# A change to a kernel

A Trainium2 kernel in raw Bass. Each change is traced through the code before it is run; then its result is given, and at the end why.

## The inputs

From the reference program:

~~~python
D_MODEL = 1024
BATCH = 1
SEQ = 256
DEPTH = 2
GRID_W = 64
CTX_LEN = 256
N_MIXERS = 3
EXPAND = 2
E_WIDTH = EXPAND * D_MODEL
HEAD_DIM = 128
N_Q_HEADS = E_WIDTH // HEAD_DIM
N_KV_HEADS = max(1, N_Q_HEADS // 4)
Q_PER_KV = N_Q_HEADS // N_KV_HEADS
KV_WIDTH = N_KV_HEADS * HEAD_DIM
WINDOW = 128
ATTN_BLOCK = 128
ROPE_THETA = 10000.0
S5_GROUP = 16
S5_GROUPS = E_WIDTH // S5_GROUP
S5_STATE = 64
S5_CHUNK = 128
HG_HEAD_DIM = 128
HG_HEADS = E_WIDTH // HG_HEAD_DIM
HG_CHUNK = 64
ATTN_IN = 2 * E_WIDTH + 2 * KV_WIDTH
S5_IN = 2 * E_WIDTH
HG_IN = 5 * E_WIDTH
NORM_EPS = 1e-5
NEG_INF = -1e30
HEAD_DIM_2 = 64
ATT_WIDTH = D_MODEL // 2
ML_WIDTH = D_MODEL // 4
POOL_WIDTH = D_MODEL - ATT_WIDTH - ML_WIDTH
MIX_WIDTH = ATT_WIDTH + ML_WIDTH + POOL_WIDTH
ATT_HEADS = ATT_WIDTH // HEAD_DIM_2
ATT_KV_HEADS = ATT_HEADS // 4
KV_WIDTH_2 = ATT_KV_HEADS * HEAD_DIM_2
ML_HEADS = ML_WIDTH // HEAD_DIM_2
POOL_WINDOWS = (2, 4, 8, 16)
POOL_GROUPS = len(POOL_WINDOWS)
CHUNK = 128
def setup_inputs(seed=0):
    out = dict(first_inputs(seed))
    for name, value in second_inputs(seed + 1).items():
        if name != "x":
            out[name + "_2"] = value
    return out
def setup_inputs(seed=0):
    import zlib
    import numpy as np
    out = dict(_drawn_inputs(seed))
    spreads = {}
    factors = {'ctx': 8.0,
     'c_ctx': 4.889,
     'ada_b': 8.0,
     'attn_w_in': 2.894,
     'attn_sink': 8.0,
     's5_w_in': 4.371,
     's5_lam_re': 64.0,
     's5_lam_im': 64.0,
     's5_log_step': 64.0,
     's5_b_re': 64.0,
     's5_b_im': 64.0,
     's5_c_re': 64.0,
     's5_c_im': 64.0,
     's5_d': 4.801,
     's5_glu_w': 8.0,
     's5_glu_b': 8.0,
     'norm_mix_2': 3.134,
     'q_norm_2': 8.0,
     'k_norm_2': 8.0,
     'ml_norm_2': 8.0,
     'pool_scale_2': 2.8,
     'norm_ffn_2': 2.759}
    for name, (base, spread) in spreads.items():
        noise = np.random.default_rng([zlib.crc32(name.encode()), seed]).standard_normal(out[name].shape)
        drawn = base * np.exp(spread * noise) if base else spread * noise
        out[name] = jnp.asarray(drawn.astype(out[name].dtype))
    for name, factor in factors.items():
        out[name] = (out[name] * factor).astype(out[name].dtype)
    return out
~~~

## The kernel

This version passes the check below. Parts that the changes do not touch are left out, as marked.

~~~python
import math
from contextlib import ExitStack
import concourse.bass as bass
from concourse import mybir
F32 = mybir.dt.float32
ALU = mybir.AluOpType
ACT = mybir.ActivationFunctionType
AX_X = mybir.AxisListType.X
MUL, ADD, SUB, MAX, MIN = ALU.mult, ALU.add, ALU.subtract, ALU.max, ALU.min
class Engine:
    def __init__(self, sem):
        self.sem, self.n, self.q, self.seen = sem, 0, [], {}
    def wait(self, *toks):
        for t in toks:
            if t is None or t == ():
                continue
            if isinstance(t, list) or not (len(t) == 2 and isinstance(t[1], int)):
                self.wait(*t)
            elif self.seen.get(id(t[0]), 0) < t[1]:
                self.seen[id(t[0])] = t[1]
                self.q.append(lambda e, t=t: e.wait_ge(t[0], t[1]))
    def do(self, f, toks):
        self.wait(*toks)
        self.n += 1
        self.q.append(lambda e: f(e).then_inc(self.sem, 1))
        return (self.sem, self.n)
    def last(self):
        return (self.sem, self.n)
    def tt(self, out, a, b, op, *w):
        return self.do(lambda e: e.tensor_tensor(out, a, b, op), w)
    def ts(self, out, a, s1, s2, op0, op1, *w):
        if s2 is None:
            return self.do(lambda e: e.tensor_scalar(out, a, s1, None, op0), w)
        return self.do(lambda e: e.tensor_scalar(out, a, s1, s2, op0, op1), w)
    def stt(self, out, a, s, b, op0, op1, *w):
        return self.do(lambda e: e.scalar_tensor_tensor(out=out, in0=a, scalar=s, in1=b, op0=op0, op1=op1), w)
    def copy(self, out, a, *w):
        return self.do(lambda e: e.tensor_copy(out, a), w)
# ... lines 39 to 44 left out
    def memset(self, out, v, *w):
        return self.do(lambda e: e.memset(out, v), w)
    def act(self, out, a, func, *w, bias=0.0, scale=1.0, accum=None):
        if accum is None:
            return self.do(lambda e: e.activation(out, a, func, bias=bias, scale=scale), w)
        return self.do(lambda e: e.activation(out, a, func, bias=bias, scale=scale, accum_out=accum), w)
    def mm(self, out, lhsT, rhs, start, stop, inc, *w):
        self.wait(*w)
        if inc:
            self.n += 1
            self.q.append(lambda e: e.matmul(out, lhsT, rhs, start=start, stop=stop, skip_group_check=True).then_inc(self.sem, 1))
        else:
            self.q.append(lambda e: e.matmul(out, lhsT, rhs, start=start, stop=stop, skip_group_check=True))
        return (self.sem, self.n)
    def tr(self, out, a, ident, inc, *w):
        self.wait(*w)
        if inc:
            self.n += 1
            self.q.append(lambda e: e.transpose(out, a, ident).then_inc(self.sem, 1))
        else:
            self.q.append(lambda e: e.transpose(out, a, ident))
        return (self.sem, self.n)
class Ring:
    def __init__(self, aps):
        self.aps, self.free, self.busy, self.i = aps, [[] for _ in aps], [False] * len(aps), 0
    def take(self):
        i = self.i
        while self.busy[i]:
            i = (i + 1) % len(self.aps)
            assert i != self.i
        self.i = (i + 1) % len(self.aps)
        self.busy[i] = True
        return i, self.aps[i], self.free[i]
    def release(self, i, *toks):
        self.busy[i] = False
        self.free[i] = list(toks)
D = 1024
# ... lines 82 to 84 left out
def build(nc, I, out, probe=None):
    ctx = ExitStack()
    with ctx:
        def sb(name, n):
            return ctx.enter_context(nc.sbuf_tensor(name, [128, n], F32))
        def sem(name):
            return ctx.enter_context(nc.semaphore(name))
        pe, dve, act, pool, sp = [Engine(sem(f"s_{x}")) for x in ("pe", "dve", "act", "pool", "sp")]
        banks = [ctx.enter_context(nc.psum_tensor(f"ps{i}", [128, 512], F32)) for i in range(8)]
        ps = Ring([b[:, :] for b in banks])
        X = sb("X", 8 * 512)[:, :].rearrange("p (k t) -> p k t", k=8)
        H = sb("H", 8 * 512)[:, :].rearrange("p (k t) -> p k t", k=8)
        wbuf = sb("wbuf", SLOT * NSLOT)
        wring = Ring([wbuf[:, i * SLOT:(i + 1) * SLOT] for i in range(NSLOT)])
        wsem = [sem(f"s_w{i}") for i in range(NSLOT)]
        wcnt = [0] * NSLOT
        CN = I["consts"].shape[1]
        C = sb("C", CN)
        VT = sb("VT", 384)
# ... lines 104 to 110 stand in the diff
        for name, n in CONST_SPEC:
            coff[name] = C[:, o:o + n]
            o += n
        ident, ones, blk = coff["ident"], coff["ones"], coff["blk"]
        nsem = [0]
        landed = []
        def dma(eng, dst, src, *w, slow=False):
            eng.wait(*w)
            s = sem(f"s_d{nsem[0]}")
            nsem[0] += 1
            landed.append((s, 16))
            eng.q.append(lambda e: e.dma_start(dst, src, allow_slow_non_contiguous=slow).then_inc(s, 16))
            return (s, 16)
        def fence():
            return [e.last() for e in (pe, dve, act, pool)]
        def load_w(parts):
            i, slot, free = wring.take()
            sp.wait(*free)
            for dst, src in parts(slot):
                sp.q.append(lambda e, dst=dst, src=src, s=wsem[i]: e.dma_start(dst, src).then_inc(s, 16))
# ... lines 131 to 137 left out
        def lin(w, K, c0, M, rhs, n, evac, ready):
            if K == 8:
                pc = 256
            else:
                pc = 128
            kk = 11 if K == 22 else K
            for c in range(0, M, pc):
                nco = min(pc, M - c)
                pans = [panel(w, k0, kk, c0 + c, nco) for k0 in range(0, K, kk)]
                for m in range(0, nco, 128):
                    mw = min(128, nco - m)
                    b, p, free = ps.take()
                    for k in range(K):
                        i, v, tok = pans[k // kk]
                        t = pe.mm(p[0:mw, 0:n], v[:, k % kk, m:m + mw], rhs(k), k == 0, k == K - 1,
                                  k == K - 1, free, tok, ready)
                    ps.release(b, *evac((c + m) // 128, p, t))
                for i, v, tok in pans:
                    wring.release(i, pe.last())
        def lin_tm(w, c0, M, tiles, evac, ready):
            i, v, tok = panel(w, 0, 8, c0, M)
            for tt in tiles:
                b, p, free = ps.take()
                for k in range(8):
                    t = pe.mm(p[:, 0:M], H[:, k, tt * 128:tt * 128 + 128], v[:, k, :], k == 0, k == 7,
# ... lines 163 to 165 left out
        t_c = dma(sp, C[:, :], I["consts"])
        V = A[:, 0:384].rearrange("p (a b) -> p a b", a=3)
        tv0 = pool.memset(V[:, :, :], 0.0)
        tv = []
        def vrow(a, r, name, n, lead=None):
            src = I[name]
            tv.append(dma(sp, V[r:r + n, a, :], src, tv0))
        vrow(0, 0, "r_c_ctx", 8)
        vrow(0, 8, "r_c", 8)
        vrow(0, 16, "r_c_ctx_2", 8)
        vrow(0, 24, "r_c_2", 8)
        vrow(0, 32, "r_ada_b", 48)
        vrow(0, 80, "r_ln_g", 16)
        vrow(0, 96, "r_ln_b", 16)
        vrow(1, 0, "r_b_ada_2", 96)
        vrow(1, 96, "r_norm_mix_2", 16)
        vrow(1, 112, "r_norm_ffn_2", 16)
        vrow(2, 0, "r_s5_glu_b", 16)
# ... lines 184 to 189 stand in the diff
        sink1 = SM[0:1, 0:16]
        tv.append(dma(sp, sink1, I["attn_sink"]))
        bg = SM[0:4, 32:40].rearrange("p (l g) -> p l g", l=2)
        t_bg = dma(sp, bg, I["b_gates_2"].rearrange("l (g h) -> h l g", h=4), slow=True)
        XIN = A[:, 1024:1024 + 4096].rearrange("p (a c) -> p a c", a=4)
        t_xin = [dma(sp, XIN[:, 0:2, :], I["ctx"][0].rearrange("(a p) c -> p a c", p=128)),
                 dma(sp, XIN[:, 2:4, :], I["x"][0].rearrange("(a p) c -> p a c", p=128))]
        b, p, free = ps.take()
        for a in range(3):
            t = pe.tr(p[:, a * 128:a * 128 + 128], V[:, a, :], ident, a == 2, free, t_c, tv)
        t = pe.mm(p[:, 384:400], ones[0:1, :], sink1, True, True, True)
        t_vt = dve.copy(VT[:, :], p[:, 0:384], t)
        SINK = SM[:, 16:32]
        t_sink = dve.copy(SINK, p[:, 384:400], t)
        ps.release(b, t_sink)
        t_cs = act.act(CS[:, :], VT[:, 0:32], ACT.Silu, t_vt)
        vec = lambda a, c: VT[:, a * 128 + c:a * 128 + c + 1]
        def transpose_in(src, tiles, toks, col0):
            last = []
            for j, tt in enumerate(tiles):
                for k0 in (0, 4):
                    b, p, free = ps.take()
                    for k in range(4):
                        t = pe.tr(p[:, k * 128:k * 128 + 128], src[:, tt, (k0 + k) * 128:(k0 + k) * 128 + 128],
# ... lines 214 to 220 left out
        def modulation(w, nch, cs0, bias, scales, *wait):
# ... lines 222 to 229 left out
            pv = p[:, 0:2 * nch].rearrange("p (c s) -> p c s", s=2)
            for s in range(2):
                t2 = dve.tt(MOD[:, 0:nch, s], pv[:, :, s], bias, ADD, t, wait)
# ... lines 233 to 236 left out
        def colsum(src, k_n, c0, mat, ready, post=None):
# ... lines 238 to 252 left out
        def _norm_rest(td, c0, g, bcol, SQ, RS, tfree, eps):
            t = sumsq(td, c0, SQ, tfree)
            b, p, t = t
            t1, tr = rsqrt(RS[:, c0:512], p[:, c0:512], D, eps, t, tfree)
# ... lines 257 to 270 left out
        def attend(items, P, PT, SMX, tfree):
# ... lines 272 to 277 left out
            def first(it):
# ... lines 279 to 284 left out
                if mask is not None:
                    t = dve.stt(pb[:, 0:n], p[:, 0:n], sc, mask, MUL, ADD, t, pf)
                    ps.release(b, t)
                    src, sc = pb[:, 0:n], 1.0
                else:
                    src = p[:, 0:n]
# ... lines 291 to 307 left out
            def second(it, st):
# ... lines 309 to 315 left out
                ti, tb, tf = ptr.take()
                t = act.act(tb[:, 0:n], p[:, 0:n], ACT.Copy, t, tf)
                ps.release(b, t)
                if it["open"]:
                    ob[0] = ps.take()
                    pe.wait(*ob[0][2])
                for j in range(n // 128):
                    tp = pe.mm(it["o"](ob[0][1]), it["v"](j), tb[:, j * 128:j * 128 + 128], j == 0,
# ... lines 324 to 328 left out
            st = {}
# ... lines 330 to 334 left out
        def ada1(l, *wait):
            return modulation(I["ada_w"][l], 24, 0, VT[:, 32 + 24 * l:56 + 24 * l], [8], *wait)
        def modulate(tm, tx, alpha):
            th = []
# ... lines 339 to 347 left out
        th, txa = modulate(tm, t_X, True)
        f0 = fence()
        KT = A[:, 0:2048].rearrange("p (g t) -> p g t", g=4)
# ... lines 351 to 360 left out
        SQ = A[:, 27184:28208].rearrange("p (a t) -> p a t", a=2)
        RS = A[:, 28208:28720]
# ... lines 363 to 374 left out
        tk = [None] * 4
# ... lines 376 to 434 left out
        res, ev = residual(txa, 0, 16)
# ... lines 436 to 438 left out
        th, txa = modulate(tm, tx, True)
        tY, YT = s5(nc, I, dict(locals()))
# ... lines 441 to 467 left out
        res, ev = residual(txa, 256, 16)
# ... lines 469 to 477 left out
        for l in range(2):
# ... lines 479 to 483 left out
            def take(n):
                a = o[0]
                o[0] += n
                assert o[0] <= AN
                return A[:, a:a + n]
            def take3(k, n=512):
                return take(k * n).rearrange("p (k t) -> p k t", k=k)
            SQ, RS = take3(2), take(512)
# ... lines 492 to 510 left out
            def rms_mod(tx, cc, nv, cs, csh, tm, SQ, RS, tfree):
                b, p, t = sumsq(tx, cc, SQ, tfree)
                t1, tr = rsqrt(RS[:, cc:512], p[:, cc:512], D, 1e-6, t, tfree)
# ... lines 514 to 516 left out
                th = []
# ... lines 518 to 526 left out
            th = rms_mod(tx, 0, VT[:, 224 + 8 * l:232 + 8 * l], 8, 0, tm, SQ, RS, f0)
            W = I["w_in_2"][l]
            def head_norm(dst, raw, c, eps_t, vcol, traw, tfree, mul2=None):
# ... lines 530 to 533 left out
                t1, tr = rsqrt(rb[:, c:512], p[:, c:512], 64, eps_t, t)
# ... lines 535 to 546 left out
            tk = [None] * 2
# ... lines 548 to 567 left out
                def f(tt, p, t):
                    n = dst.shape[2]
                    t1 = act.act(dst[:, tt, :], p[:, 0:n], ACT.Copy, t, f0)
                    acc.append(t1)
                    return [t1]
# ... lines 573 to 623 left out
                def f(m, p, t):
                    t1 = act.act(dst[:, m, cc:512], p[:, 0:512 - cc], func, t, f0)
                    acc.append(t1)
                    return [t1]
# ... lines 628 to 652 left out
            for a in range(2):
                b, p, free = ps.take()
                for gg in range(2):
                    r = slice(64 * gg, 64 * gg + 64)
                    gi = 2 * a + gg
# ... lines 658 to 744 left out
            res, ev = residual(f0, c0, 16)
            lin(I["w_out_2"][l], 8, 0, D, lambda k: MX[:, k, c0:512], nc0, ev, tmx)
            fence_h = fence()
            th = rms_mod(res, c0, VT[:, 240 + 8 * l:248 + 8 * l], 32, 24, tm, SQ, RS, fence_h)
# ... lines 749 to 769 left out
            res, ev = residual(None, c0, 40)
# ... lines 771 to 774 left out
        if probe is None:
            f3 = fence()
            SQ = A[:, 0:1024].rearrange("p (a t) -> p a t", a=2)
            RS = A[:, 1024:1536]
            b, p, t = sumsq(tx, 256, SQ, f3)
            t1, tr = rsqrt(RS[:, 256:512], p[:, 256:512], D, 1e-6, t)
# ... lines 781 to 785 left out
def finish(nc, L):
    ps, pe, dve, dma, sp, A, X, ident, out, fence = [L[k] for k in (
# ... lines 788 to 792 left out
    for a in range(2):
        tl = []
        for k0 in (0, 4):
# ... lines 796 to 800 left out
            tl.append(t)
        touts.append(dma(sp, out[0, a * 128:a * 128 + 128, :], OUT[:, a, :], tl))
    sp.wait(*touts, L["landed"], [(s, n) for s, n in zip(L["wsem"], L["wcnt"])], fence())
    block = L["ctx"].enter_context(nc.Block())
    @block.sync
    def _(e):
        for f in sp.q:
            f(e)
    @block.gpsimd
    def _(e):
# ... lines 811 to 813 left out
    def _(e):
        for f in act.q:
            f(e)
    @block.vector
    def _(e):
        for f in dve.q:
            f(e)
    @block.tensor
    def _(e):
# ... lines 823 to 831 stand in the diff
        a = o[0]
# ... lines 833 to 855 stand in the diff
    V.ts(t1b, xr, 0.5, -0.5, MIN, MAX, a)
    V.ts(t2b, t1b, 1.0 / 5040, 1.0 / 720, MUL, ADD, V.last())
    for cf in (1.0 / 120, 1.0 / 24, 1.0 / 6, 0.5, 1.0):
        V.tt(t2b, t2b, t1b, MUL, V.last())
        V.ts(t2b, t2b, cf, None, ADD, None, V.last())
    V.tt(t2b, t2b, t1b, MUL, V.last())
    V.tt(t3b, t1b, xr, ALU.is_equal, V.last())
    V.ts(t1b, e1, -1.0, None, ADD, None, t_e, V.last())
    V.tt(t2b, t2b, t1b, SUB, V.last())
    V.tt(t2b, t2b, t3b, MUL, V.last())
    V.tt(e1, t2b, t1b, ADD, V.last())
    V.ts(t1b, xi, 1.0 / (2 * math.pi), 12582912.0, MUL, ADD, V.last())
    V.ts(t1b, t1b, -12582912.0, None, ADD, None, V.last())
    for part in (6.28125, 1.9350051879882812e-03, 3.0199159819e-07):
        V.stt(xi, t1b, -part, xi, MUL, ADD, V.last())
    V.ts(xi, xi, 0.5, 1.5707963, MUL, MIN, V.last())
    V.ts(xi, xi, -1.5707963, None, MAX, None, V.last())
    V.ts(t1b, xi, -1.0, None, MUL, None, V.last())
    V.tt(t1b, t1b, xi, MAX, V.last())
    t = V.ts(t1b, t1b, -1.0, 1.5707963267948966, MUL, ADD, V.last())
    act.act(sh, xi, ACT.Sin, t)
    t = act.act(ch, t1b, ACT.Sin, t)
    V.ts(t3b, e1, 1.0, -2.0, ADD, MUL, t)
    V.tt(t3b, t3b, sh, MUL, V.last())
    V.tt(xr, t3b, sh, MUL, V.last())
    V.tt(xr, xr, e1, ADD, V.last())
    V.tt(xi, t3b, ch, MUL, V.last())
    V.ts(xi, xi, -1.0, None, MUL, None, V.last())
    V.tt(t1b, lre, lre, MUL, V.last())
    V.tt(t2b, lim, lim, MUL, V.last())
    V.tt(t1b, t1b, t2b, ADD, V.last())
    V.recip(t1b, t1b, V.last())
    V.tt(t2b, xr, lre, MUL, V.last())
    V.tt(t3b, xi, lim, MUL, V.last())
    V.tt(t2b, t2b, t3b, ADD, V.last())
    V.tt(sh, t2b, t1b, MUL, V.last())
    V.tt(t2b, xi, lre, MUL, V.last())
    V.tt(t3b, xr, lim, MUL, V.last())
    V.tt(t2b, t2b, t3b, SUB, V.last())
    V.tt(ch, t2b, t1b, MUL, V.last())
    t = V.ts(xr, xr, 1.0, None, ADD, None, V.last())
    b, p, free = ps.take()
    for j, s in enumerate((xr, xi, sh, ch)):
# ... lines 899 to 1127 stand in the diff
    i = np.arange(128)
    c = {}
    c["ident"] = np.eye(128)
    c["ones"] = np.ones((128, 128))
    c["blk"] = (i[:, None] // 64 == i[None, :] // 64)
    def perm(h):
        m = np.zeros((128, 128))
        for j in range(128):
# ... lines 1136 to 1139 left out
        return m
    c["perm1"] = perm(32)
    c["perm2"] = perm(16)
    s = np.zeros((128, 4, 128))
    s2 = np.zeros((128, 2, 128))
    for h in range(4):
        s[h, h, :] = 1
        s2[h, h // 2, 64 * (h % 2):64 * (h % 2) + 64] = 1
# ... lines 1148 to 1157 stand in the diff
    def tables(nf, inv, reps):
        ar, ac = row[None] * inv[:, None], col[None] * inv[:, None]
        ang = np.concatenate([ar, ar, ac, ac] * reps, 0).astype(f)
        return np.stack([np.cos(ang), np.sin(ang)], 1).astype(f)
    inv1 = np.power(f(10000.0), -np.arange(32, dtype=f) / f(32)).astype(f)
    inv2 = (f(1) / np.power(f(10000.0), np.arange(0, 32, 2, dtype=f) / f(32))).astype(f)
    mask = np.zeros((128, 2, 512), f)
    for a in range(2):
        d = np.abs((a * 128 + i)[:, None] - pos[None, :])
        mask[:, a, 256:] = np.where(d <= 128, 0.0, -1e30)
    band = np.zeros((256, 4, 256))
    for g, w in enumerate((2, 4, 8, 16)):
        for t in range(256):
            lo, hi = max(t - w // 2, 0), min(t + w // 2, 256)
            band[lo:hi, g, t] = 1.0 / (hi - lo)
            band[t, g, t] -= 1.0
    tri = np.stack([i[None, :] >= i[:, None], i[None, :] <= i[:, None]], 1).astype(f)
# ... lines 1175 to 1183 stand in the diff
    import concourse.bacc as _bacc
    from concourse import mybir as _mybir
    from concourse.bass_utils import run_bass_kernel_spmd as _run
    arrays = {n: _np.ascontiguousarray(inputs[n]) for n in _INS}
    for n in _ROWS:
        arrays["r_" + n] = _np.ascontiguousarray(inputs[n]).reshape(-1, 128)
    arrays.update(constants())
    nc = _bacc.Bacc("TRN2", target_bir_lowering=False, num_devices=1)
    aps = {n: nc.dram_tensor("in_" + n, a.shape, _mybir.dt.from_np(a.dtype), kind="ExternalInput").ap()
           for n, a in arrays.items()}
    out = nc.dram_tensor("out_0", (1, 256, 1024), _mybir.dt.float32, kind="ExternalOutput").ap()
# ... lines 1195 to 1197 left out
~~~

## The check

Each version is built for the chip and then run in the instruction-level simulator with its race detector on. The run must end, and the outputs must be finite and agree with the reference within bounds. A version can fail by a data race, a semaphore race, a deadlock, NaN or inf, wrong values, a read of memory that it has not written, or a refusal by the build. The simulator fills memory that was never written with NaN and refuses most reads of bytes that still belong to an earlier tile.

## Change 1, to the kernel above

~~~diff
--- before.py
+++ after.py
@@ -104,7 +104,7 @@
         MOD = sb("MOD", 96)[:, :].rearrange("p (c s) -> p c s", s=2)
         CS = sb("CS", 32)
         SM = sb("SM", 256)
-        AN = 33800
+        AN = 34150
         A = sb("A", AN)
         coff = {}
         o = 0
@@ -184,6 +184,7 @@
         vrow(2, 16, "r_final_norm_2", 8)
         vrow(2, 24, "r_pool_scale_2", 4)
         vrow(2, 28, "r_ml_norm_2", 4)
+        vrow(2, 36, "r_s5_d", 16)
         for hh in range(2):
             tv.append(dma(sp, V[32:34, 2, hh * 64:hh * 64 + 64], I["q_norm_2"], tv0))
             tv.append(dma(sp, V[34:36, 2, hh * 64:hh * 64 + 64], I["k_norm_2"], tv0))
@@ -823,9 +824,10 @@
         for f in pe.q:
             f(e)
 def s5(nc, I, L):
-    (ps, pe, dve, act, pool, sp, A, H, ident, lin, th, dma, fence, sem, coff) = [L[k] for k in (
-        "ps", "pe", "dve", "act", "pool", "sp", "A", "H", "ident", "lin", "th", "dma", "fence", "sem", "coff")]
-    Zm, rep = coff["shift"], coff["rep"]
+    (ps, pe, dve, act, pool, sp, A, H, ident, lin, th, dma, sem, coff, X, VT) = [L[k] for k in (
+        "ps", "pe", "dve", "act", "pool", "sp", "A", "H", "ident", "lin", "th", "dma", "sem", "coff", "X", "VT")]
+    fence = L["fence"]
+    Zm = coff["shift"]
     f0 = fence()
     o = [4096]
     def take(n):
@@ -833,23 +835,22 @@
         o[0] += n
         assert o[0] <= L["AN"], o[0]
         return A[:, a:a + n]
+    def by_group(n):
+        return take(8 * n).rearrange("p (j g) -> p j g", j=8)
     YT = A[:, 0:4096].rearrange("p (k t) -> p k t", k=16)
-    AR, AI = [take(9 * 128).rearrange("p (j q) -> p j q", j=9) for _ in range(2)]
-    WR, WI = [take(8 * 128).rearrange("p (j q) -> p j q", j=8) for _ in range(2)]
-    SA = take(2 * 2 * 2 * 64).rearrange("p (x d r g) -> p x d r g", x=2, d=2, r=2)
-    DR = take(128)
+    WR, WI, CR_, CI_ = [by_group(128) for _ in range(4)]
+    SA = take(512).rearrange("p (x r g) -> p x r g", x=2, r=2)
     mark = o[0]
+    AR, AI = [take(9 * 128).rearrange("p (j g) -> p j g", j=9) for _ in range(2)]
     lre, lim, xr, xi, e1, sh, ch, t1b, t2b, t3b = [take(128) for _ in range(10)]
     dt = take(4)
-    ts = [dma(pool, lre, I["s5_lam_re"][0].rearrange("d (g r) p -> (d g) (r p)", r=2), f0),
-          dma(pool, lim, I["s5_lam_im"][0].rearrange("d (g r) p -> (d g) (r p)", r=2), f0),
-          dma(pool, dt[:, 0:2], I["s5_log_step"][0].rearrange("d (g r) -> (d g) r", r=2), f0)]
-    dd = take(16)
-    t_dd = dma(pool, dd, I["s5_d"][0].rearrange("(g m) -> g m", m=16), f0)
-    t = act.act(dt[:, 2:4], dt[:, 0:2], ACT.Exp, ts)
+    tl = [dma(pool, lre, I["s5_lam_re"][0].rearrange("d g p -> g d p"), f0),
+          dma(pool, lim, I["s5_lam_im"][0].rearrange("d g p -> g d p"), f0),
+          dma(pool, dt[:, 0:2], I["s5_log_step"][0].rearrange("d g -> g d"), f0, slow=True)]
+    t = act.act(dt[:, 2:4], dt[:, 0:2], ACT.Exp, tl)
     for r in range(2):
         c = slice(64 * r, 64 * r + 64)
-        a = dve.ts(xr[:, c], lre[:, c], dt[:, 2 + r:3 + r], None, MUL, None, t, ts)
+        a = dve.ts(xr[:, c], lre[:, c], dt[:, 2 + r:3 + r], None, MUL, None, t, tl)
         a = dve.ts(xi[:, c], lim[:, c], dt[:, 2 + r:3 + r], None, MUL, None)
     V = dve
     t_e = act.act(e1, xr, ACT.Exp, a)
@@ -899,229 +900,258 @@
         tt = pe.tr(p[:, j * 128:j * 128 + 128], s, ident, j == 3, free, t)
     V.copy(AR[:, 1, :], p[:, 0:128], tt, f0)
     V.copy(AI[:, 1, :], p[:, 128:256])
-    V.copy(WR[:, 0, :], p[:, 256:384])
-    t = V.copy(WI[:, 0, :], p[:, 384:512])
+    V.copy(lre, p[:, 256:384])
+    t = V.copy(lim, p[:, 384:512])
     ps.release(b, t)
-    t = V.memset(AR[:, 0, :], 1.0)
-    t = V.memset(AI[:, 0, :], 0.0)
-    def cmul(dr, di, ar, ai, br, bi, u1, u2):
-        V.tt(u1, ar, br, MUL, V.last())
-        V.tt(u2, ai, bi, MUL)
-        V.tt(dr, u1, u2, SUB, V.last())
-        V.tt(u1, ar, bi, MUL, V.last())
-        V.tt(u2, ai, br, MUL, V.last())
-        return V.tt(di, u1, u2, ADD, V.last())
+    V.memset(AR[:, 0, :], 1.0)
+    V.memset(AI[:, 0, :], 0.0)
+    def cmul(dr, di, ar, ai, br, bi):
+        V.tt(t1b, ar, br, MUL, V.last())
+        V.tt(t2b, ai, bi, MUL)
+        V.tt(dr, t1b, t2b, SUB, V.last())
+        V.tt(t1b, ar, bi, MUL, V.last())
+        V.tt(t2b, ai, br, MUL, V.last())
+        return V.tt(di, t1b, t2b, ADD, V.last())
     for j in range(2, 9):
-        cmul(AR[:, j, :], AI[:, j, :], AR[:, j - 1, :], AI[:, j - 1, :], AR[:, 1, :], AI[:, 1, :], t1b, t2b)
-    for j in range(1, 8):
-        t_w = cmul(WR[:, j, :], WI[:, j, :], AR[:, j, :], AI[:, j, :], WR[:, 0, :], WI[:, 0, :], t1b, t2b)
-    for d in range(2):
-        for r in range(2):
-            V.copy(SA[:, 0, d, r, :], AR[:, 8, d * 64:d * 64 + 64], V.last())
-            t_sa = V.ts(SA[:, 1, d, r, :], AI[:, 8, d * 64:d * 64 + 64], -1.0 if r == 0 else 1.0, None, MUL, None, t_w)
-    b, p, free = ps.take()
-    t = pe.tr(p[0:16, 0:128], dd, ident, True, free, t_dd)
-    t = V.copy(t3b[0:16, :], p[0:16, 0:128], t, V.last())
-    t = pe.mm(p[:, 128:256], rep[0:16, :], t3b[0:16, :], True, True, True, t)
-    t_dr = V.copy(DR, p[:, 128:256], t)
-    ps.release(b, t_dr)
+        cmul(AR[:, j, :], AI[:, j, :], AR[:, j - 1, :], AI[:, j - 1, :], AR[:, 1, :], AI[:, 1, :])
+    V.wait(V.last())
+    for dst, src in ((CR_, AR), (CI_, AI)):
+        V.copy(dst[0:64], src[0:64, 1:9, :])
+        V.copy(dst[64:128], src[64:128, 8:0:-1, :])
+    for j in range(8):
+        for rows, jj in ((slice(0, 64), 7 - j), (slice(64, 128), j)):
+            V.tt(t1b[rows], AR[rows, jj, :], lre[rows], MUL, V.last())
+            V.tt(t2b[rows], AI[rows, jj, :], lim[rows], MUL)
+            V.tt(WR[rows, j, :], t1b[rows], t2b[rows], SUB, V.last())
+            V.tt(t1b[rows], AR[rows, jj, :], lim[rows], MUL, V.last())
+            V.tt(t2b[rows], AI[rows, jj, :], lre[rows], MUL, V.last())
+            V.tt(WI[rows, j, :], t1b[rows], t2b[rows], ADD, V.last())
+    for r in range(2):
+        V.copy(SA[:, 0, r, :], AR[:, 8, :])
+        t_w = V.ts(SA[:, 1, r, :], AI[:, 8, :], -1.0 if r == 0 else 1.0, None, MUL, None)
     fp = fence()
     o[0] = mark
-    NQ = 4
-    S = take(64 * 64).rearrange("p (s d r g) -> p s d r g", s=64, d=2, r=2)
-    TM = take(128).rearrange("p (x d r g) -> p x d r g", x=2, d=2, r=2)
-    PT = take(1024).rearrange("p (k s c) -> p k s c", k=2, s=8)
-    U = take(1024).rearrange("p (g c) -> p g c", g=16)
-    BR, BI = [take(1024).rearrange("p (g j n) -> p g j n", g=8, j=8) for _ in range(2)]
-    U1 = take(1024).rearrange("p (g j n) -> p g j n", g=8, j=8)
-    BMR, BMI = [take(1024).rearrange("p (g q) -> p g q", g=8) for _ in range(2)]
-    KP = [take(256) for _ in range(2)]
-    TT = take(2048).rearrange("p (g t m) -> p g t m", g=16, t=8)
-    YQ = take(1024).rearrange("p (g c) -> p g c", g=32)
-    BB = [[take(128).rearrange("p (g n) -> p g n", g=8) for _ in range(2)] for _ in range(2)]
-    CR = [[take(128) for _ in range(2)] for _ in range(2)]
-    CC = [[[take(128).rearrange("p (g m) -> p g m", g=8) for _ in range(2)] for _ in range(2)] for _ in range(2)]
-    CB = [[take(256).rearrange("p (g r m) -> p g r m", g=8, r=2) for _ in range(2)] for _ in range(2)]
-    t_cb0 = None
-    for d in range(2):
-        for r in range(2):
-            t_cb0 = pool.memset(CB[d][r], 0.0, fp)
-    s_u, s_y = sem("s_u"), sem("s_y")
-    n_u, n_y = 0, 0
-    s_b = sem("s_b")
-    n_b = 0
-    fu = fp
-    fb = fp
-    fs = fp
-    fyq = fp
-    t_y_all = []
+    SS = [take(4096).rearrange("p (s r g) -> p s r g", s=64, r=2) for _ in range(2)]
+    HY = take(2048).rearrange("p (r g c) -> p r g c", r=2, g=32)
+    TM = take(128).rearrange("p (x r g) -> p x r g", x=2, r=2)
+    PTS = [X[:, 4 * i:4 * i + 4, 0:256].rearrange("p (k a) (s c) -> p k a s c", k=2, s=4) for i in range(2)]
+    US = [take(1024).rearrange("p (g c) -> p g c", g=16) for _ in range(2)]
+    BR, BI, U1 = [take(1024).rearrange("p (g j n) -> p g j n", g=8, j=8) for _ in range(3)]
+    BM = [take(1024).rearrange("p (g q) -> p g q", g=8) for _ in range(2)]
+    TT = take(1024).rearrange("p (g t m) -> p g t m", g=8, t=8)
+    KT, KP = take(256), take(256)
+    BB = [[take(256).rearrange("p (g n) -> p g n", g=16) for _ in range(2)] for _ in range(2)]
+    CRW = [take(256).rearrange("p (k q) -> p k q", k=2) for _ in range(2)]
+    CC = [[take(512).rearrange("p (g m) -> p g m", g=32) for _ in range(2)] for _ in range(2)]
+    CB = [take(256).rearrange("p (g d m) -> p g d m", g=8, d=2) for _ in range(2)]
+    YC = [take(1024).rearrange("p (t g m) -> p t g m", t=8, g=8) for _ in range(2)]
+    for r in range(2):
+        t_cb0 = pool.memset(CB[r], 0.0, fp)
+    scr = [nc.dram_tensor(f"scr{i}", (131072,), F32, kind="Internal").ap() for i in range(2)]
+    s_p, s_u, s_c = [sem("s_p0"), sem("s_p1")], [sem("s_u0"), sem("s_u1")], [sem("s_c0"), sem("s_c1")]
     Wp = I["s5_w_in"][0]
-    def stack(dr, di, wr, wi, br, bi, *w):
-        t = V.tt(dr, wr, br, MUL, *w)
-        t = V.tt(U1, wi, bi, MUL, *w)
-        t = V.tt(dr, dr, U1, SUB, t)
-        t1 = V.tt(di, wr, bi, MUL)
+    u_free = [fp, fp]
+    b_free = [fp, fp]
+    c_free = fp
+    got = {}
+    def project(b2):
+        i = b2 % 2
+        n = b2 // 2 + 1
+        PT, U = PTS[i], US[i]
+        tp = []
+        def ev(m, p, t):
+            pv = p.rearrange("p (c s) -> p s c", s=8)
+            t1 = act.act(PT[:, m, :, :, :], pv.rearrange("p (a s) c -> p a s c", a=2), ACT.Copy, t, fp, rd)
+            t2 = act.act(YT[:, 2 * b2 + m, :].rearrange("p (t c) -> p t c", t=8), pv[:, :, 32:64], ACT.Copy, t, fp,
+                         scale=VT[:, 256 + 36 + 2 * b2 + m:256 + 37 + 2 * b2 + m])
+            tp.append(t1)
+            return [t2]
+        rd = (s_p[i], 32 * (n - 1)) if n > 1 else None
+        lin(Wp, 8, 256 * b2, 256, lambda k: H[:, k, :], 512, ev, th)
+        for m in range(2):
+            pool.wait(tp[m])
+            pool.q.append(lambda e, m=m: e.dma_start(
+                scr[i].rearrange("(k p a f) -> k p a f", k=2, p=128, a=2)[m],
+                PT[:, m].rearrange("p a s c -> p a (s c)")).then_inc(s_p[i], 16))
+        pool.wait((s_p[i], 32 * n), u_free[i])
+        src = scr[i].rearrange("(g n s c) -> s n g c", g=16, n=16, s=8)
+        for s in range(8):
+            pool.q.append(lambda e, s=s: e.dma_start(U[s * 16:s * 16 + 16, :, :], src[s]).then_inc(s_u[i], 16))
+        pool.wait(b_free[i], c_free)
+        g0 = 16 * b2
+        for r, nm in enumerate(("s5_b_re", "s5_b_im")):
+            for d in range(2):
+                pool.q.append(lambda e, r=r, nm=nm, d=d: e.dma_start(
+                    BB[i][r][64 * d:64 * d + 64], I[nm][0, d, g0:g0 + 16].rearrange("g p n -> p g n")).then_inc(s_c[i], 16))
+        for r, nm in enumerate(("s5_c_re", "s5_c_im")):
+            for k in range(2):
+                pool.q.append(lambda e, r=r, nm=nm, k=k: e.dma_start(
+                    CRW[r][:, k, :].rearrange("q (d p) -> q d p", d=2),
+                    I[nm][0, :, g0 + 8 * k:g0 + 8 * k + 8].rearrange("d g m p -> (g m) d p")).then_inc(s_c[i], 16))
+        got[b2] = ((s_u[i], 128 * n), (s_c[i], 128 * n))
+    def stack(wr, wi, br, bi, *w):
+        def wv(a):
+            return a.rearrange("p j g -> p g j").unsqueeze(3).to_broadcast([128, 8, 8, 16])
+        def bv(a):
+            return a.unsqueeze(2).to_broadcast([128, 8, 8, 16])
+        wr, wi, br, bi = wv(wr), wv(wi), bv(br), bv(bi)
+        V.tt(BR, wr, br, MUL, *w, V.last())
+        t = V.tt(U1, wi, bi, MUL)
+        t = V.tt(BR, BR, U1, SUB, t)
+        t1 = V.tt(BI, wr, bi, MUL)
         t = V.tt(U1, wi, br, MUL, t)
-        return V.tt(di, di, U1, ADD, t, t1)
-    for q in range(NQ):
-        for hb in range(2):
-            bt = 2 * q + hb
-            tp = [None, None]
-            def ev(m, p, t):
-                tp[m] = act.act(PT[:, m, :, :], p.rearrange("p (c s) -> p s c", s=8), ACT.Copy, t, fu)
-                return [tp[m]]
-            lin(Wp, 8, 256 * bt, 256, lambda k: H[:, k, :], 512, ev, th)
-            pool.wait(*tp, fu)
-            for g8 in range(8):
-                for s in range(8):
-                    def f(e, g8=g8, s=s):
-                        e.dma_start(U[s * 16:s * 16 + 16, g8:16:8, :],
-                                    PT[g8 * 16:g8 * 16 + 16, :, s, :]).then_inc(s_u, 16)
-                    pool.q.append(f)
-                    n_u += 16
-            t_u = (s_u, n_u)
-            g0 = 16 * bt
-            sp.wait(fb)
-            for d in range(2):
-                for r, nm in enumerate(("s5_b_re", "s5_b_im")):
-                    def f(e, d=d, r=r, nm=nm, g0=g0):
-                        e.dma_start(BB[d][r], I[nm][0, d, g0:g0 + 16].rearrange("(g r) p n -> (r p) g n", r=2)).then_inc(s_b, 16)
-                    sp.q.append(f)
-                for r, nm in enumerate(("s5_c_re", "s5_c_im")):
-                    for g in range(8):
-                        def f(e, d=d, r=r, nm=nm, g0=g0, g=g):
-                            e.dma_start(CR[d][r][g * 16:g * 16 + 16, :].rearrange("m (r p) -> m r p", r=2),
-                                        I[nm][0, d, g0 + 2 * g:g0 + 2 * g + 2].rearrange("r m p -> m r p")).then_inc(s_b, 16)
-                        sp.q.append(f)
-            n_b += 16 * (4 + 32)
-            t_b = (s_b, n_b)
+        return V.tt(BI, BI, U1, ADD, t, t1)
+    flat = lambda a: a.rearrange("p j n -> p (j n)")
+    s_free = [fp, fp]
+    yc_free = [fp, fp]
+    def enter(b2):
+        nonlocal c_free
+        i, q = b2 % 2, b2 // 2
+        U, S, CCq = US[i], SS[q % 2], CC[q % 2]
+        t_u, t_b = got[b2]
+        for k in range(2):
+            T = 2 * b2 + k
+            gq = 8 * (T % 4)
             b, p, free = ps.take()
-            for d in range(2):
-                for r in range(2):
-                    j = 2 * d + r
-                    t = pe.tr(p[:, j * 128:j * 128 + 128], CR[d][r], ident, j == 3, free, t_b)
-            for d in range(2):
-                for r in range(2):
-                    j = 2 * d + r
-                    src = p[:, j * 128:j * 128 + 128].rearrange("p (g m) -> p g m", g=8)
-                    t1 = act.act(CC[hb][d][r], src, ACT.Copy, t, fs if hb == 0 else None, fb)
-                    for par in range(2):
-                        rr = slice(64 * par, 64 * par + 64)
-                        t2 = act.act(CB[d][r][rr, :, par, :], src[rr], ACT.Copy, t_cb0, scale=1.0 if r == 0 else -1.0)
+            for r in range(2):
+                t = pe.tr(p[:, r * 128:r * 128 + 128], CRW[r][:, k, :], ident, r == 1, free, t_b)
+            last_pe = pe.last()
+            for r in range(2):
+                src = p[:, r * 128:r * 128 + 128].rearrange("p (g m) -> p g m", g=8)
+                act.act(CCq[r][:, gq:gq + 8, :], src, ACT.Copy, t, s_free[q % 2])
+                for d in range(2):
+                    rr = slice(64 * d, 64 * d + 64)
+                    act.act(CB[r][rr, :, d, :], src[rr], ACT.Copy, t_cb0, last_pe, scale=1.0 if r == 0 else -1.0)
             t_c = act.last()
             ps.release(b, t_c)
-            for d in range(2):
-                cols = slice(64 * d + 8 * bt, 64 * d + 8 * bt + 8)
-                def wv(W_):
-                    a = W_[:, 0:8, cols].rearrange("p j g -> p g j")
-                    if d == 0:
-                        a = a[:, :, ::-1]
-                    return a.unsqueeze(3).to_broadcast([128, 8, 8, 16])
-                def bv(B_):
-                    return B_.unsqueeze(2).to_broadcast([128, 8, 8, 16])
-                t = stack(BR, BI, wv(WR), wv(WI), bv(BB[d][0]), bv(BB[d][1]), t_w, t_b, fp, pe.last())
-                for src, dst in ((BR, BMR), (BI, BMI)):
-                    for h4 in range(2):
-                        b, p, free = ps.take()
-                        for g in range(4):
-                            tt = pe.tr(p[:, g * 128:g * 128 + 128], src[:, 4 * h4 + g, :, :].rearrange("p j n -> p (j n)"),
-                                       ident, g == 3, free, t)
-                        tb = act.act(dst[:, 4 * h4:4 * h4 + 4, :], p.rearrange("p (g q) -> p g q", g=4), ACT.Copy, tt,
-                                     fp, pe.last())
-                        ps.release(b, tb)
+            t = stack(WR[:, :, 8 * T:8 * T + 8], WI[:, :, 8 * T:8 * T + 8], BB[i][0][:, 8 * k:8 * k + 8],
+                      BB[i][1][:, 8 * k:8 * k + 8], t_b, pe.last(), fp)
+            for B_, dst in ((BR, BM[0]), (BI, BM[1])):
+                for h4 in range(2):
+                    b, p, free = ps.take()
+                    for g in range(4):
+                        tt = pe.tr(p[:, g * 128:g * 128 + 128], flat(B_[:, 4 * h4 + g]), ident, g == 3, free, t)
+                    tb = act.act(dst[:, 4 * h4:4 * h4 + 4, :], p.rearrange("p (g q) -> p g q", g=4), ACT.Copy, tt, fp)
+                    ps.release(b, tb)
+            b, p, free = ps.take()
+            for st in range(2):
+                for g4 in range(4):
+                    g = 4 * st + g4
+                    for r, B_ in enumerate((BR, BI)):
+                        tt = pe.mm(p[32 * g4:32 * g4 + 32, st * 128:st * 128 + 128],
+                                   CB[r][:, g].rearrange("p d m -> p (d m)"), flat(B_[:, g]), r == 0, r == 1,
+                                   g == 7 and r == 1, free, t_c)
+            tk = act.act(KT, p[:, 0:256], ACT.Copy, tt, fp)
+            ps.release(b, tk)
+            for r in range(2):
+                for h4 in range(2):
+                    b, p, free = ps.take()
+                    for g4 in range(4):
+                        g = 4 * h4 + g4
+                        gi = 8 * k + g
+                        if gi < 15:
+                            rhs, n = U[:, gi:gi + 2, :].rearrange("p g c -> p (g c)"), 128
+                        else:
+                            rhs, n = U[:, gi, :], 64
+                        tt = pe.mm(p[:, g4 * 128:g4 * 128 + n], BM[r][:, g, :], rhs, True, True, g4 == 3, free, tb, t_u)
+                    src = p.rearrange("p (g x c) -> p x c g", g=4, x=2)[:, 0]
+                    gs = slice(gq + 4 * h4, gq + 4 * h4 + 4)
+                    act.act(S[0:64, :, r, gs], src[0:64], ACT.Copy, tt, s_free[q % 2])
+                    act.act(S[64:128, 31::-1, r, gs], src[64:128, 0:32], ACT.Copy)
+                    t_in = act.act(S[64:128, 63:31:-1, r, gs], src[64:128, 32:64], ACT.Copy)
+                    ps.release(b, t_in)
+            b, p, free = ps.take()
+            for st in range(2):
+                tt = pe.tr(p[:, st * 128:st * 128 + 128], KT[:, st * 128:st * 128 + 128], ident, st == 1, free, tk)
+            tk = act.act(KP, p[:, 0:256], ACT.Copy, tt, fp)
+            ps.release(b, tk)
+            KPv = KP.rearrange("p (g d m) -> p d g m", g=8, d=2)
+            for t4 in range(2):
                 b, p, free = ps.take()
-                for g in range(8):
-                    pe.mm(p[:, g * 32:g * 32 + 32], BR[:, g, :, :].rearrange("p j n -> p (j n)"),
-                          CB[d][0][:, g, :, :].rearrange("p r m -> p (r m)"), True, False, False, free, t, t_c)
-                    tt = pe.mm(p[:, g * 32:g * 32 + 32], BI[:, g, :, :].rearrange("p j n -> p (j n)"),
-                               CB[d][1][:, g, :, :].rearrange("p r m -> p (r m)"), False, True, True)
-                tk = act.act(KP[d], p[:, 0:256], ACT.Copy, tt, fu)
-                ps.release(b, tk)
-                for r, BM in enumerate((BMR, BMI)):
-                    b, p, free = ps.take()
-                    for g in range(8):
-                        for par in range(2):
-                            tt = pe.mm(p[64 * par:64 * par + 64, g * 64:g * 64 + 64], BM[:, g, 64 * par:64 * par + 64],
-                                       U[:, 2 * g + par, :], True, True, g == 7 and par == 1, free, tb, t_u)
-                    src = p.rearrange("p (g c) -> p c g", g=8)
-                    gs = slice(8 * hb, 8 * hb + 8)
-                    if d == 0:
-                        t1 = dve.copy(S[:, :, d, r, gs], src, tt, fs)
-                    else:
-                        dve.copy(S[:, 31::-1, d, r, gs], src[:, 0:32, :], tt, fs)
-                        t1 = dve.copy(S[:, 63:31:-1, d, r, gs], src[:, 32:64, :], tt, fs)
-                    ps.release(b, t1)
-            for t2_ in range(4):
+                for u in range(4):
+                    tq_ = 4 * t4 + u
+                    for d in range(2):
+                        c1 = 112 + (7 - tq_) * 16 if d == 0 else 112 - tq_ * 16
+                        tt = pe.mm(p[:, u * 128:u * 128 + 128], Zm[:, c1:c1 + 128], KPv[:, d], d == 0, d == 1,
+                                   u == 3 and d == 1, free, tk)
+                t1 = act.act(TT[:, :, 4 * t4:4 * t4 + 4, :], p.rearrange("p (t g m) -> p g t m", t=4, g=8), ACT.Copy,
+                             tt, fp)
+                ps.release(b, t1)
+            rr = slice(32 * (T % 4), 32 * (T % 4) + 32)
+            for h4 in range(2):
                 b, p, free = ps.take()
-                for u in range(2):
-                    tq_ = 2 * t2_ + u
-                    c1 = 112 + (7 - tq_) * 16
-                    c2 = 112 - tq_ * 16
-                    pe.mm(p[:, u * 256:u * 256 + 256], Zm[:, c1:c1 + 128], KP[0], True, False, False, free, tk)
-                    tt = pe.mm(p[:, u * 256:u * 256 + 256], Zm[:, c2:c2 + 128], KP[1], False, True, True)
-                t1 = act.act(TT[:, :, 2 * t2_:2 * t2_ + 2, :], p.rearrange("p (t g m) -> p g t m", t=2, g=16), ACT.Copy,
-                             tt, fu)
-                ps.release(b, t1)
-            b, p, free = ps.take()
-            for g in range(16):
-                tt = pe.mm(p[:, g * 32:g * 32 + 32], TT[:, g, :, :].rearrange("p t m -> p (t m)"), U[:, g, 32:64], True,
-                           True, g == 15, free, t1, t_u)
-            for g in range(16):
-                gg = 16 * hb + g
-                t1 = dve.stt(YQ[:, gg, :], U[:, g, 32:64], DR[:, 16 * bt + g:16 * bt + g + 1],
-                             p[:, g * 32:g * 32 + 32], MUL, ADD, tt, t_dr, fyq)
-            ps.release(b, t1)
-            fu = fence()
-            fb = fence()
-        a1 = SA[:, 0, :, :, 16 * q:16 * q + 16]
-        a2 = SA[:, 1, :, :, 16 * q:16 * q + 16]
-        t = V.last()
+                for g4 in range(4):
+                    g = 4 * h4 + g4
+                    tt = pe.mm(p[rr, g4 * 128:g4 * 128 + 128], U[:, 8 * k + g, 32:64], flat(TT[:, g]), True, True,
+                               g4 == 3, free, t1)
+                t2 = act.act(YC[q % 2][rr, :, 4 * h4:4 * h4 + 4, :], p[rr, :].rearrange("p (g t m) -> p t g m", g=4, t=8),
+                             ACT.Copy, tt, yc_free[q % 2])
+                ps.release(b, t2)
+        u_free[i] = fence()
+        b_free[i] = fence()
+        c_free = fence()
+        return t_in
+    def recur(q, t_in):
+        S = SS[q % 2]
+        a1, a2 = SA[:, 0, :, 32 * q:32 * q + 32], SA[:, 1, :, 32 * q:32 * q + 32]
+        t = t_in
         for s in range(1, 64):
-            t1 = V.tt(TM[:, 0], a1, S[:, s - 1], MUL, t, t_sa)
-            t2 = V.tt(TM[:, 1], a2, S[:, s - 1, :, ::-1, :], MUL)
+            t1 = V.tt(TM[:, 0], a1, S[:, s - 1], MUL, t, t_w)
+            t2 = V.tt(TM[:, 1], a2, S[:, s - 1, ::-1, :], MUL)
             t3 = V.tt(S[:, s], S[:, s], TM[:, 0], ADD, t1)
             t = V.tt(S[:, s], S[:, s], TM[:, 1], ADD, t2, t3)
-        t_s = t
-        for hb in range(2):
-            bt = 2 * q + hb
-            by, py, fy = zip(*[ps.take() for _ in range(2)])
-            pe.wait(*fy)
-            for d in range(2):
-                cols = slice(64 * d + 8 * bt, 64 * d + 8 * bt + 8)
-                def av(A_):
-                    a = A_[:, 1:9, cols].rearrange("p j g -> p g j")
-                    if d == 1:
-                        a = a[:, :, ::-1]
-                    return a.unsqueeze(3).to_broadcast([128, 8, 8, 16])
-                def cv(B_):
-                    return B_.unsqueeze(2).to_broadcast([128, 8, 8, 16])
-                t = stack(BR, BI, av(AR), av(AI), cv(CC[hb][d][0]), cv(CC[hb][d][1]), t_c, pe.last())
-                t = V.ts(BI, BI, -1.0, None, MUL, None, t)
-                for g in range(8):
-                    for par in range(2):
-                        rr = slice(64 * par, 64 * par + 64)
-                        c = g * 32
-                        for r, B_ in enumerate((BR, BI)):
-                            rhs = S[rr, 31:63, d, r, 8 * hb + g] if d == 0 else S[rr, 62:30:-1, d, r, 8 * hb + g]
-                            tt = pe.mm(py[par][:, c:c + 32], B_[rr, g, :, :].rearrange("p j n -> p (j n)"), rhs,
-                                       d == 0 and r == 0 and g == 0, d == 1 and r == 1, r == 1, t, t_s)
-            for par in range(2):
-                ys = YQ[:, 16 * hb + par:16 * hb + 16:2, :]
-                t1 = dve.tt(ys, ys, py[par][:, 0:256].rearrange("p (g c) -> p g c", g=8), ADD, tt)
-                ps.release(by[par], t1)
-        fs = fence()
-        pool.wait(t1, f0)
-        for g8 in range(8):
-            for s in range(8):
-                def f(e, g8=g8, s=s, q=q):
-                    e.dma_start(YT[g8 * 16:g8 * 16 + 16, 4 * q:4 * q + 4, s * 32:s * 32 + 32],
-                                YQ[s * 16:s * 16 + 16, g8:32:8, :]).then_inc(s_y, 16)
-                pool.q.append(f)
-                n_y += 16
-        fyq = (s_y, n_y)
-    return (s_y, n_y), YT
+        return t
+    def leave(q, t_s, pe_hy):
+        S, CCq, Y = SS[q % 2], CC[q % 2], YC[q % 2]
+        for r in range(2):
+            act.act(HY[0:64, r], S[0:64, 31:63, r, :].rearrange("p s g -> p g s"), ACT.Copy, t_s, pe_hy)
+            t_h = act.act(HY[64:128, r], S[64:128, 62:30:-1, r, :].rearrange("p s g -> p g s"), ACT.Copy)
+        yb = [ps.take() for _ in range(2)]
+        for T4 in range(4):
+            T = 4 * q + T4
+            t = stack(CR_[:, :, 8 * T:8 * T + 8], CI_[:, :, 8 * T:8 * T + 8], CCq[0][:, 8 * T4:8 * T4 + 8],
+                      CCq[1][:, 8 * T4:8 * T4 + 8], pe.last())
+            t = V.ts(BI, BI, -1.0, None, MUL, None, t)
+            for g in range(8):
+                for r, B_ in enumerate((BR, BI)):
+                    tt = pe.mm(yb[g // 4][1][32 * T4:32 * T4 + 32, (g % 4) * 128:(g % 4) * 128 + 128],
+                               HY[:, r, 8 * T4 + g, :], flat(B_[:, g]), r == 0, r == 1, g == 7 and r == 1,
+                               yb[0][2], yb[1][2], t, t_h)
+        for h4 in range(2):
+            ys = Y[:, :, 4 * h4:4 * h4 + 4, :]
+            ty = V.tt(ys, ys, yb[h4][1].rearrange("p (g t m) -> p t g m", g=4, t=8), ADD, tt)
+            ps.release(yb[h4][0], ty)
+        for t4 in range(2):
+            b, p, free = ps.take()
+            for u in range(4):
+                pe.wait(*free, ty)
+                tt = pe.tr(p[:, u * 128:u * 128 + 128], Y[:, 4 * t4 + u].rearrange("p g m -> p (g m)"), ident, u == 3)
+            for k in range(4):
+                dst = YT[:, 4 * q + k, t4 * 128:t4 * 128 + 128]
+                src = p.rearrange("p (t k c) -> p k t c", t=4, k=4)[:, k]
+                t_y = V.tt(dst.rearrange("p (t c) -> p t c", t=4), dst.rearrange("p (t c) -> p t c", t=4), src, ADD, tt)
+            ps.release(b, t_y)
+        s_free[q % 2] = fence()
+        yc_free[q % 2] = fence()
+        return t_y, tt
+    project(0)
+    project(1)
+    t_in, hy = None, None
+    pend = None
+    for b2 in range(8):
+        t_in = enter(b2)
+        if pend is not None:
+            t_y, hy = leave(*pend, hy)
+            pend = None
+        if b2 + 2 < 8:
+            project(b2 + 2)
+        if b2 % 2 == 1:
+            pend = (b2 // 2, recur(b2 // 2, t_in))
+    t_y, hy = leave(*pend, hy)
+    pool.wait(*[(s_p[i], 32 * 4) for i in range(2)])
+    return t_y, YT
 CONST_SPEC = [("ident", 128), ("ones", 128), ("blk", 128), ("perm1", 128), ("perm2", 128), ("sel", 512),
-              ("sel2", 256), ("shift", 352), ("rep", 128)]
+              ("sel2", 256), ("shift", 352)]
 def constants():
     import numpy as np
     f = np.float32
@@ -1148,10 +1178,6 @@
     c["sel"] = s.reshape(128, 512)
     c["sel2"] = s2.reshape(128, 256)
     c["shift"] = (i[:, None] == np.arange(352)[None, :] - 112)
-    r = np.zeros((128, 128))
-    for m in range(16):
-        r[m, m::16] = 1
-    c["rep"] = r
     consts = np.concatenate([c[n].astype(f) for n, _ in CONST_SPEC], 1)
     pos = np.arange(256)
     row, col = (pos // 64).astype(f), (pos % 64).astype(f)
@@ -1175,9 +1201,9 @@
     return {"consts": consts, "rope1": tables(32, inv1, 1), "rope2": tables(16, inv2, 2), "mask1": mask,
             "band": band.reshape(2, 128, 4, 256).transpose(1, 0, 2, 3).astype(f), "tri": tri}
 _ROWS = ["c_ctx", "c", "c_ctx_2", "c_2", "ada_b", "ln_g", "ln_b", "b_ada_2", "norm_mix_2", "norm_ffn_2", "s5_glu_b",
-         "final_norm_2", "pool_scale_2", "ml_norm_2"]
+         "final_norm_2", "pool_scale_2", "ml_norm_2", "s5_d"]
 _INS = ["x", "ctx", "ada_w", "w_out", "attn_w_in", "attn_sink", "s5_w_in", "s5_lam_re", "s5_lam_im", "s5_log_step",
-        "s5_b_re", "s5_b_im", "s5_c_re", "s5_c_im", "s5_d", "s5_glu_w", "ctx_2", "w_ada_2", "w_in_2", "b_gates_2",
+        "s5_b_re", "s5_b_im", "s5_c_re", "s5_c_im", "s5_glu_w", "ctx_2", "w_ada_2", "w_in_2", "b_gates_2",
         "q_norm_2", "k_norm_2", "pool_w_2", "w_out_2", "w_ffn_gate_2", "w_ffn_up_2", "w_ffn_down_2"]
 def kernel(**inputs):
     import numpy as _np
~~~

### Trace

1. The diff, hunk by hunk:
 - `AN` goes from 33800 to 34150.
 - `vrow(2, 36, "r_s5_d", 16)` is added: rows 36..51 of `V[:, 2]`, so `VT` columns 292..307.
 - The `s5` header takes `X` and `VT` and drops `rep`.
 - The parameter phase now lays out groups on partitions and d, p on columns. It fills `lre`, `lim`, `dt` by pool DMAs.
 - Powers go to `AR/AI`; `CR_/CI_/WR/WI` hold the forward direction in partitions 0..63 and the backward in 64..127. `SA` becomes (x, r, g).
 - The main phase gets new buffers: `SS`, `HY`, `PTS` (inside `X`), `US`, `BB`, `CRW`, `CC`, `CB`, `YC`, DRAM `scr`, and semaphores `s_p`, `s_u`, `s_c`, two of each.
 - The loop becomes `project`, `enter`, `recur`, `leave`, with `project` running two batches ahead.
 - Constant `rep` goes; `_ROWS` and `_INS` follow.

2. Does the arena fit? It starts at 4096. Four `by_group(128)` give 8192 and `SA` gives mark 8704. Then `SS` 16896, `HY` 18944, `TM` 19072, `US` 21120, `BR/BI/U1` 24192, `BM` 26240, `TT` 27264, `KT/KP` 27776, `BB` 28800, `CRW` 29312, `CC` 31360, `CB` 31872, `YC` 33920. This is below 34150. SBUF grows by 350 - 128 = 222 floats, 888 bytes; the full total cannot be formed.

3. Who writes the D vector? `s5_d` has 2048 values, hence 16 rows; rows 32..35 of the same block belong to q_norm and k_norm, so 36 is clear. `VT[:, 256 + 36 + 2 * b2 + m]` reaches 292..307 for b2 = 0..7. The scalar queue has already waited `t_vt` for `t_cs`. Closed.

4. Is `PTS` in `X[:, :, 0:256]` safe? The writing `ev` waits `fp`, a fence after modulation. The residual that follows `s5` is `residual(txa, 256, 16)`, so only columns from 256 on are carried. The reload of columns 0:256 is in left-out lines. DMA reads of PT end before `s_p` is full, and pool waits `(s_p[i], 32 * n)` before the `U` loads, on which PE waits. Closed for the printed part.

5. The DRAM bounce: write index is channel*512 + s*64 + c; the read `(g n s c)` with g=16, n=16, s=8 gives the same. For b2 = 0: two writes, `s_p[0]` = 32, then eight reads, `s_u[0]` = 128. For b2 = 2 the next writes wait `tp[m]`, a scalar token later than `enter(0)`'s scalar work, which waited PE work that waited `s_u[0] >= 128`. The overwrite is ordered. For b2 = 7, n = 4: 128 and 512. No wait can be met by a later batch, since each batch is issued after the previous one of that index has finished. Closed.

6. The double buffering of batch data: `US[i]`, `BB[i]`, `PTS[i]`, `scr[i]` all carry `i = b2 % 2`. `CRW` is `[take(256)... for _ in range(2)]`, and its index in use is `r`: `CRW[r][:, k, :]`. The pair is real/imaginary, not batch parity. Are two batches ever in flight on it?

7. By hand, first trips. `project(0)` executes `pool.wait(b_free[0], c_free)` with `c_free = fp`, then queues four DMAs into `CRW[0]` and `CRW[1]`, counted on `s_c[0]`; 4 B loads and 4 C loads give 128. `project(1)` follows before any `enter`; `c_free` is still `fp`, so its wait adds nothing. It queues four DMAs into the same `CRW[r][:, k, :]`, counted on `s_c[1]`.

8. Does anything order the second set behind the first? Between them pool waits on `tp[m]` of batch 1, on `s_p[1] >= 32` and on `u_free[1] = fp`. None depends on `s_c[0]`. The same pool queue does not help: the Trainium skill's DMA page says two DMAs on one engine and queue are not ordered, and only the completion semaphore gives an order. The two sets of writes to one region are unordered.

9. The reader. `enter(0)` runs `pe.tr(p[...], CRW[r][:, k, :], ident, ..., t_b)` with `t_b = (s_c[0], 128)`. It does not wait for `s_c[1]`, and batch 1's DMA does not wait for this transpose. So this read of `CRW` races with batch 1's write as well.

10. Middle trip. At the end of `enter(0)`, `c_free = fence()`. `project(2)` then waits that fence and overwrites `CRW` with groups 32..47. Only afterwards is `enter(1)` issued, reading `CRW` after `s_c[1] >= 128`. Nothing makes the DMA of batch 2 wait for `enter(1)`, as `c_free` covers `enter(0)` alone. Therefore batch 1 may also read batch 2's C rows. The pattern holds through `project(7)` after `enter(5)`, beside `enter(6)`. At the last trips no project follows, but `enter(6)` may read batch 7's rows. Finding: an unordered write/write and write/read on `CRW` on every schedule.

11. Other shared single buffers. `BR/BI/U1`: `stack` is given `pe.last()`, so PE reads of the previous contents finish. `BM`, `KT`, `KP`, `TT` are written by the scalar engine after PE tokens `tt`, later on the PE than the earlier readers, so in-order completion covers them. `CB` copies wait `last_pe`. Clear.

12. `CC[q % 2]` and `SS[q % 2]`: written by `enter` under `s_free[q % 2]`, set by `leave` two rounds before. For q = 2, `enter(4)` precedes `leave(1)`, but the buffer is that of q = 0, released by `leave(0)` inside b2 = 2. `YC` goes the same way. Closed.

13. PSUM: in the K product each 32-row quadrant starts its own group, r == 0 then r == 1 completes before the next, so a cleared bit does not hit an open sum. Output rows 32*g4 lie on column tiles 0/32/64/96. For gi = 15 only 64 columns are written and only `x = 0` is read back. Closed.

14. `recur`: q = 0 runs after `enter(1)`; `t_in` is the last scalar token, covering both batches' `S` writes. The DVE chain waits each token it needs, and `leave` waits `t_s`. `HY` is rewritten under `pe_hy`, a PE token later than its reads. Clear.

15. Build legality: the `lre` load gives a `[128, 128]` destination to a `[128, 2, 64]` source, equal in element count. The Trainium skill does not say that shapes must match, and whether the builder refuses this is not visible; the verdict is not rested on it. `b_gates`-style `slow=True` is set for the one-element-run `dt` load.

16. No wait cycle appears: PE, scalar and vector queues only wait on earlier-issued work, and `take` never holds more than a few of eight banks. Weighing: the `CRW` fault is certain on every schedule, first met between `project(0)` and `project(1)`, before any numeric effect is compared. Wrong values would also follow from it, but the race comes first. Forecast: a data race on `CRW`, DMA against DMA or against the PE transpose.

Verdict before the run: it fails with a data race (chance of passing: 4 in 100).

### Result

The version failed with a data race.

~~~text
RaceCondition: Single-core race (core 0)
WRITE(A) without proper synchronization with prior op READ(A) which is PE instruction #1421, but this WRITE is only synchronized with PE instructions through #1420. The current op is SDMA packets on SWDGE queue 0 (qPoolDynamic) engines 0,1,2,3,4,5,6,7,8,9,10,11,12,13,14,15 (#37 on engine 0).
Prior Instruction I-10463 :  PE Matmult wait:S[s_c0]>=128 out=[dt.float32@ps2_set:[[512, 128], [1, 128]]] in=[dt.float32@C_set:[[1760, 128], [1, 128]], dt.float32@A_set+28800:[[34150, 128], [1, 128]]] start_tensor_calc=True stop_tensor_calc=True is_transpose=True tile_size=(128, 128) tile_position=(0, 0) 
Current Instruction I-723 :  PL DMACopy out=[dt.float32@A_set+28800:[[34150, 128], [64, 2], [1, 64]]] in=[dt.float32@in_s5_c_re_set+16384:[[64, 128], [131072, 2], [1, 64]]] queue=qPoolDynamic mode=Copy oob_is_err=True cce_op=AluOpType.bypass single_packet=False ant_dge_precooked=False  update:S[s_c1]+=16
~~~

## Trying a fix

Step 9 found it. I-10463 is the transpose of `CRW[0][:, 0, :]`, at A+28800, in `enter(0)`, waiting `s_c0` for 128. I-723 is the `s5_c_re` load of `project(1)`: offset 16384 is group 16. Only the PE's #1420 was ordered before it, not #1421.

~~~diff
--- before.py
+++ after.py
@@ -978,5 +978,5 @@
         for s in range(8):
             pool.q.append(lambda e, s=s: e.dma_start(U[s * 16:s * 16 + 16, :, :], src[s]).then_inc(s_u[i], 16))
-        pool.wait(b_free[i], c_free)
+        pool.wait(b_free[i])
         g0 = 16 * b2
         for r, nm in enumerate(("s5_b_re", "s5_b_im")):
@@ -984,9 +984,4 @@
                 pool.q.append(lambda e, r=r, nm=nm, d=d: e.dma_start(
                     BB[i][r][64 * d:64 * d + 64], I[nm][0, d, g0:g0 + 16].rearrange("g p n -> p g n")).then_inc(s_c[i], 16))
-        for r, nm in enumerate(("s5_c_re", "s5_c_im")):
-            for k in range(2):
-                pool.q.append(lambda e, r=r, nm=nm, k=k: e.dma_start(
-                    CRW[r][:, k, :].rearrange("q (d p) -> q d p", d=2),
-                    I[nm][0, :, g0 + 8 * k:g0 + 8 * k + 8].rearrange("d g m p -> (g m) d p")).then_inc(s_c[i], 16))
         got[b2] = ((s_u[i], 128 * n), (s_c[i], 128 * n))
     def stack(wr, wi, br, bi, *w):
@@ -1010,4 +1005,11 @@
         U, S, CCq = US[i], SS[q % 2], CC[q % 2]
         t_u, t_b = got[b2]
+        g0 = 16 * b2
+        pool.wait(c_free)
+        for r, nm in enumerate(("s5_c_re", "s5_c_im")):
+            for k in range(2):
+                pool.q.append(lambda e, r=r, nm=nm, k=k: e.dma_start(
+                    CRW[r][:, k, :].rearrange("q (d p) -> q d p", d=2),
+                    I[nm][0, :, g0 + 8 * k:g0 + 8 * k + 8].rearrange("d g m p -> (g m) d p")).then_inc(s_c[i], 16))
         for k in range(2):
             T = 2 * b2 + k
~~~

Each C load now waits the fence that closes the previous `enter`, so no two batches share `CRW`, and the arena does not grow. `s_c[i]` still gains 64 in `project` and 64 in `enter`, so 128 * n holds. Pool reaches the loads of `enter(1)` after `project(2)`, which waits only for `enter(0)`: no cycle. Numeric faults hidden by the race and unprinted reloads of `X` remain the risk. Chance of passing: 73 in 100.

The patched version passed the check.

The pass confirms that the order now given to `CRW` closes the race; the patched version was not run on a chip. It cures the fault and gives up fetching C rows ahead of the previous `enter`; waiting for that batch's last `CRW` transpose would do. "Each C load" is false for `enter(0)`, whose `c_free` is `fp`. `project(2)` does not wait "only for `enter(0)`": pool also waits its own `tp[m]` and `s_p[0]`.

## Why change 1 failed

The rule, from the message and the code: a DMA overwrite must be ordered after the last read of the bytes by a compute engine other than the one that issues it, by the reader's token or a later one. The old kernel kept it with `sp.wait(fb)`, where `fb` was a fence taken at the end of each batch. A chip could be harmed: nothing keeps batch 1's rows out until batch 0 is transposed, so `enter(0)` may transpose batch 1's rows.

The trace in hindsight. Steps 6, 7 and 9 decided it; step 9 names the reported pair. Step 10's continuation, `enter(1)` against batch 2's load, follows the same code but was not run. Step 16's "first met between `project(0)` and `project(1)`" is not borne out by the run: the write/write pair is not in the message. Step 8 is wrong to call that pair unordered. Pool issues batch 1's C loads after `s_p[1] >= 32`, the full count of two DMAs issued after batch 0's C loads, and the Trainium skill's DMA page says that each engine's increment lands only after every earlier write of that engine. In the patched version the C loads of `enter(1)` also wait a fence over transposes that themselves waited `s_c[0]`. Step 14 calls `t_in` the last scalar token; it is only the last one that writes `S`, since the copies into `KP`, `TT` and `YC` follow it, but that is enough for `recur`. The space sum of step 2 recounts to 33920, and the patch adds nothing to it. The result settles step 15's doubt about the `lre` load, since the build accepted it. Step 4 rests partly on left-out lines.

To carry over. When a change prefetches batches ahead, check every buffer that the prefetch fills: one without a batch index needs each refill to be ordered after the previous batch's last read, and a free token still holding its initial value at the second prefetch does not order it after the first batch's reads.
